# A change to a kernel

A Trainium2 kernel in Tile for eight cores. Each change is traced through the code before it is run; then its result is given, and at the end why.

## The inputs

From the reference program:

~~~python
D_MODEL = 1024
BATCH = 1
SEQ = 256
DEPTH = 2
CTX_LEN = 256
GRID_W = 64
Q_BLOCK = 128
ROPE_BASE = 10000.0
NORM_EPS = 1e-6
MLA_HEADS = 8
MLA_NOPE = 64
MLA_ROPE = 32
MLA_V = 64
Q_LORA = 256
KV_LORA = 128
MLA_WIDTH = MLA_HEADS * MLA_V
CONV_CH = 512
CONV_WIDTH = 31
DIFF_HEADS = 4
DIFF_HD = 64
DIFF_WIDTH = DIFF_HEADS * 2 * DIFF_HD
N_BRANCH = 3
IN_SPLITS = (Q_LORA, KV_LORA, MLA_ROPE, 2 * CONV_CH, DIFF_WIDTH, DIFF_WIDTH, DIFF_WIDTH, N_BRANCH * D_MODEL)
IN_COLS = Q_LORA + KV_LORA + MLA_ROPE + 2 * CONV_CH + 3 * DIFF_WIDTH + N_BRANCH * D_MODEL
N_GROUPS = 4
EXPERTS_PER_GROUP = 8
N_EXPERTS = N_GROUPS * EXPERTS_PER_GROUP
TOP_K_IN_GROUP = 2
EXPERT_FF = 256
kernel_name = 'hybrid_mla_conformer_diffattn_hmoe_block'
~~~

## The kernel

This version passes the check below. Parts that the changes do not touch are left out, as marked.

~~~python
import math
import numpy as np
from concourse import mybir
import concourse.bass as bass
F32 = mybir.dt.float32
BF = mybir.dt.bfloat16
FH = mybir.dt.float16
I32 = mybir.dt.int32
ACT = mybir.ActivationFunctionType
ALU = mybir.AluOpType
AX = mybir.AxisListType
GROUPS = [list(range(8))]
EPS = 1e-6
HS = 1.0 / 16.0
C_GLU, C_DQ, C_DK, C_DV, C_G = 416, 1440, 1952, 2464, 2976
def input_shard_spec():
    ax = ("core_a", "core_b", "hbm")
    return {
        "x": (None, ax, None),
        "ctx": (None, ax, None),
        "w_ada": (None, None, ax),
        "b_ada": (None, ax),
        "w_gate": (None, ax, None, None),
        "w_up": (None, ax, None, None),
        "w_down": (None, ax, None, None),
    }
def _tables():
    tok = np.arange(256)
    row = (tok // 64).astype(np.float32)
    col = (tok % 64).astype(np.float32)
    def ang(rot):
        n = rot // 4
        inv = (np.float32(10000.0) ** (-np.arange(n, dtype=np.float32) / np.float32(n))).astype(np.float32)
        return np.concatenate([row[:, None] * inv, col[:, None] * inv], axis=-1).astype(np.float32)
    a = ang(32).T
    d = ang(64).T
    cosd = np.concatenate([np.cos(d), np.cos(d)], 0)
    sind = np.concatenate([np.sin(d), -np.sin(d)], 0)
    rope_d = np.stack([cosd, sind], 1).astype(np.float32)
    rope_a = np.zeros((48, 2, 256), np.float32)
    rope_a[0:16, 0], rope_a[32:48, 0] = np.cos(a), np.cos(a)
    rope_a[0:16, 1], rope_a[32:48, 1] = np.sin(a), -np.sin(a)
    rope_k = np.zeros((8, 48, 2, 64), np.float32)
    for r in range(8):
        rope_k[r, :, :, 0:32] = rope_a[:, :, r * 32 : (r + 1) * 32]
        rope_k[r, :, 0, 32:64] = 1.0
    sel = np.zeros((8, 32, 4, 128), np.float16)
    for r in range(8):
        for e in range(4):
            sel[r, r * 4 + e, e, :] = 1.0
    return rope_d, rope_a, rope_k, sel
def kernel(tc, ins, outs):
    nc = tc.nc
    V, S, T, PL, SY = nc.vector, nc.scalar, nc.tensor, nc.gpsimd, nc.sync
    pid = nc.sync.partition_id()
    rope_d_np, rope_a_np, rope_k_np, sel_np = _tables()
    import ml_dtypes
    identb_d = nc.inline_tensor(np.eye(128).astype(ml_dtypes.bfloat16))
    roped_d = nc.inline_tensor(rope_d_np)
    ropea_d = nc.inline_tensor(rope_a_np)
    ropek_d = nc.inline_tensor(rope_k_np)
    sel_d = nc.inline_tensor(sel_np)
    from contextlib import ExitStack
    with ExitStack() as st:
        cst = st.enter_context(tc.sbuf_pool(name="cst", bufs=1))
        wp = st.enter_context(tc.sbuf_pool(name="wp", bufs=1))
        wsp = st.enter_context(tc.sbuf_pool(name="wsp", bufs=13))
        fp_ = st.enter_context(tc.sbuf_pool(name="fp", bufs=10))
        hp_ = st.enter_context(tc.sbuf_pool(name="hp", bufs=7))
        g8 = st.enter_context(tc.sbuf_pool(name="g8", bufs=2))
        atp = st.enter_context(tc.sbuf_pool(name="atp", bufs=2))
        class _WK:
            def tile(self, shape, dt, name):
                n = int(np.prod(shape[1:])) * (4 if dt == F32 else 2)
                if n > 1024:
                    return fp_.tile(shape, dt, name=name, tag="f")
                return hp_.tile(shape, dt, name=name, tag="h")
        wk = _WK()
        def stream(shape, src, dep=None):
            t = wsp.tile(shape, BF, name="wst", tag="ws")
            after(SY.dma_start(out=t[:], in_=src), dep)
            return t
        one = st.enter_context(tc.sbuf_pool(name="one", bufs=1))
        sm = st.enter_context(tc.sbuf_pool(name="sm", bufs=3))
        psp = st.enter_context(tc.psum_pool(name="psp", bufs=4))
        psa = st.enter_context(tc.psum_pool(name="psa", bufs=2))
        def ps(shape, dt=F32, name="ps"):
            return psp.tile(shape, dt, name=name, tag="b")
        S.preload_act_table_set("natural_log_exp_and_others")
        def after(ins, dep):
            if dep is not None:
                tc.add_manual_dep(ins.ins, dep.ins.name, mybir.DependencyInfo(mybir.DependencyClass.Sync, mybir.DependencyReason.DATA), reason="paced load")
        def sigmoid(out, x):
            P = x.shape[0]
            V.tensor_scalar(out, x, -44.0, None, op0=ALU.max)
            S.activation(out, out, ACT.Exp, scale=-1.0)
            S.activation(out, out, ACT.Ln, bias=ones[0:P, 0:1])
            S.activation(out, out, ACT.Exp, scale=-1.0)
        def gather(dst, src, pattern):
            with tc.collective(replica_groups=GROUPS, shared_outs=[dst], sems=1) as cc:
                inc = cc.remote_dma_broadcast_einops(dst, src, remote_sem=cc.sems[0], repeat=pattern)
                cc.wait_inc(cc.sems[0], inc, acquire=[dst])
        def a2a(dst, src, pattern):
            with tc.collective(replica_groups=GROUPS, shared_outs=[dst], sems=1) as cc:
                inc = cc.remote_dma_broadcast_einops(dst, src, remote_sem=cc.sems[0], rearrange=pattern)
                cc.wait_inc(cc.sems[0], inc, acquire=[dst])
        xrow = wk.tile([64, 1024], BF, name="xrow")
        rows = cst.tile([128, 128], BF, name="rows")
        rowb = cst.tile([128, 128], BF, name="rowb")
        rows64 = cst.tile([64, 64], BF, name="rows64")
        identb = cst.tile([128, 128], BF, name="identb")
        ident = cst.tile([128, 128], F32, name="ident")
# ... lines 113 to 116 left out
        def addrows(eng, tile, key, ap, at, n, base=0):
            off[key] = base + at
            eng.dma_start(out=tile[at : at + n, :], in_=ap)
        addrows(SY, rows, "c", ins["c"].rearrange("o (k p) -> (o k) p", p=128), 0, 8)
        addrows(S, rows, "cc", ins["c_ctx"].rearrange("(k p) -> k p", p=128), 8, 8)
        SY.dma_start(out=identb[:], in_=identb_d[:, :])
        addrows(S, rows, "bada", ins["b_ada"].rearrange("l (k p) -> (l k) p", p=128), 16, 12)
        addrows(S, rows, "n1", ins["norm1_g"].rearrange("l (k p) -> (l k) p", p=128), 28, 16)
        wada = {}
        def load_ada(l, dep=None):
            wada[l] = [stream([128, 8, 256], ins["w_ada"][l][:, 256 * i : 256 * i + 256].rearrange("(k p) c -> p k c", p=128), dep) for i in range(3)]
        load_ada(0)
        SY.dma_start(out=xrow[0:32, :], in_=ins["x"][0])
        SY.dma_start(out=xrow[32:64, :], in_=ins["ctx"][0])
# ... lines 131 to 139 left out
        identh = cst.tile([128, 128], FH, name="identh")
        V.tensor_copy(identh[:], identb[:])
        V.tensor_copy(ident[:], identb[:])
        ones = cst.tile([128, 128], F32, name="ones")
        V.memset(ones[:], 1.0)
        eps = cst.tile([128, 1], F32, name="eps")
        V.memset(eps[:], EPS)
        vec = cst.tile([128, 256], F32, name="vec")
# ... lines 148 to 151 left out
        cth = cst.tile([128, 16], F32, name="cth")
        sigmoid(cth[:], cc_in)
        V.tensor_tensor(cth[:], cth[:], cc_in, op=ALU.mult)
        cs = cst.tile([128, 8, 2, 2], FH, name="cs")
# ... lines 156 to 159 left out
        V.tensor_tensor(clo, cv, chi, op=ALU.subtract)
# ... lines 161 to 163 left out
        xT = cst.tile([128, 8, 64], F32, name="xT")
        V.tensor_copy(xT[:], xps[:])
        lam_init = [0.8 - 0.6 * math.exp(-0.3 * l) for l in range(2)]
        v64 = cst.tile([64, 64], F32, name="v64")
        nlam = cst.tile([128, 2], F32, name="nlam")
        def late_vectors():
# ... lines 170 to 175 left out
            lamp = cst.tile([64, 4], F32, name="lamp")
            V.tensor_tensor(lamp[:, 0:2], v64[:, 48:50], v64[:, 50:52], op=ALU.mult)
            V.tensor_tensor(lamp[:, 2:4], v64[:, 52:54], v64[:, 54:56], op=ALU.mult)
            lps = ps([128, 4])
            T.matmul(lps[:], ones[0:64, :], lamp[:], start=True, stop=True)
            lame = cst.tile([128, 4], F32, name="lame")
            S.activation(lame[:], lps[:], ACT.Exp)
            V.tensor_tensor(nlam[:], lame[:, 2:4], lame[:, 0:2], op=ALU.subtract)
            for l in range(2):
                V.tensor_scalar(nlam[:, l : l + 1], nlam[:, l : l + 1], -lam_init[l], None, op0=ALU.add)
        ropet = cst.tile([112, 2, 256], F32, name="ropet")
        roped = ropet[0:64]
        ropea = ropet
        ropek = cst.tile([48, 2, 64], F32, name="ropek")
        selh = cst.tile([32, 4, 128], FH, name="selh")
        def load_tables():
            SY.dma_start(out=roped, in_=roped_d[:, :, :])
            SY.dma_start(out=ropea[64:112], in_=ropea_d[:, :, :])
            SY.dma_start(out=ropek[:], in_=ropek_d[bass.ds(pid, 1)].rearrange("o p a t -> (o p) a t"))
            SY.dma_start(out=selh[:], in_=sel_d[bass.ds(pid, 1)].rearrange("o p a t -> (o p) a t"))
        def rsqrt(out, ss, n):
            P = ss.shape[0]
            S.activation(out, ss, ACT.Ln, scale=1.0 / n, bias=eps[0:P])
            S.activation(out, out, ACT.Exp, scale=-0.5)
        def bc(ap, axis, shape):
            return ap.unsqueeze(axis).to_broadcast(shape)
        def ada_layer(l, mid=lambda: None):
            aps = ps([128, 6, 4])
# ... lines 204 to 206 left out
            asb = sm.tile([128, 6, 4], F32, name="asb")
            V.tensor_copy(asb[:], aps[:])
            own = sm.tile([128, 2, 6], F32, name="aown")
            for s in range(2):
                V.tensor_tensor(own[:, s, :], asb[:, :, s], asb[:, :, 2 + s], op=ALU.add)
                o = off["bada"] + l * 6
                V.tensor_tensor(own[:, s, :], own[:, s, :], vec[:, o : o + 6], op=ALU.add)
            allc = one.tile([128, 8, 12], F32, name=f"adag{l}")
            gather(allc[:], own[:].rearrange("p s j -> p (s j)"), "R p f -> S p R f")
            mid()
            ada = one.tile([128, 2, 48], F32, name=f"ada{l}")
# ... lines 218 to 221 left out
            for nm, q, g in (("1", 1, "n1"), ("2", 4, "n2")):
                sc = one.tile([128, 2, 8], F32, name=f"sc{l}{nm}")
# ... lines 224 to 227 left out
            return res
        def kst(ap, ns):
            return ap[:, 0:ns, :].rearrange("p s k -> p k s").unsqueeze(3).to_broadcast([128, 8, ns, 32])
        def norm_mod(xt, n, ns, sc, sh, name):
            sq = wk.tile([128, 8, n], F32, name="sq")
            S.activation(sq[:], xt, ACT.Square)
            sps = ps([128, n])
            for k in range(8):
                T.matmul(sps[:], ones[:], sq[:, k, :], start=(k == 0), stop=(k == 7))
            r = sm.tile([128, n], F32, name="rn")
            rsqrt(r[:], sps[:], 1024)
            h = wk.tile([128, 8, n], F32, name="h")
            V.tensor_tensor(h[:], xt, bc(r[:], 1, [128, 8, n]), op=ALU.mult)
            hv = h[:].rearrange("p k (s j) -> p k s j", s=ns)
            V.tensor_tensor(hv, hv, kst(sc, ns), op=ALU.mult)
            V.tensor_tensor(hv, hv, kst(sh, ns), op=ALU.add)
            return h
        def split(hi, lo, src, eng=None):
            S.copy(hi, src)
            V.tensor_tensor(lo, src, hi, op=ALU.subtract)
        W = [dict(), dict()]
        krw = [cst.tile([128, 8, 48], BF, name=f"krw{l}") for l in range(2)]
        uqw = [cst.tile([128, 2, 112], BF, name=f"uqw{l}") for l in range(2)]
        for t_ in krw + uqw:
            V.memset(t_[:], 0.0)
        def load_proj(l):
# ... lines 254 to 256 left out
            w["s"] = wp.tile([128, 8, 416], BF, name="w_s")
# ... lines 258 to 261 left out
            w["glu"] = wp.tile([128, 8, 128], BF, name="w_glu")
            SY.dma_start(out=w["glu"][:, :, 0:64], in_=kp(wi[:, bass.ds(pid * 64 + C_GLU, 64)]))
            SY.dma_start(out=w["glu"][:, :, 64:128], in_=kp(wi[:, bass.ds(pid * 64 + (C_GLU + 512), 64)]))
            w["qk"] = wp.tile([128, 8, 128], BF, name="w_qk")
            SY.dma_start(out=w["qk"][:, :, 0:64], in_=kp(wi[:, bass.ds(pid * 64 + C_DQ, 64)]))
            SY.dma_start(out=w["qk"][:, :, 64:128], in_=kp(wi[:, bass.ds(pid * 64 + C_DK, 64)]))
            w["dv"] = wp.tile([128, 8, 128], BF, name="w_dv")
# ... lines 269 to 273 left out
            w["ukv"] = wp.tile([128, 128], BF, name="w_ukv")
            SY.dma_start(out=w["ukv"][:], in_=ins["w_ukv"][l][:, bass.ds(pid * 128, 128)])
            cw = wp.tile([31, 128], BF, name="w_cv")
# ... lines 277 to 279 left out
            w["gt"] = wp.tile([128, 8, 384], BF, name="w_gt")
            SY.dma_start(out=w["gt"][:], in_=kp(wi[:, bass.ds(pid * 384 + C_G, 384)]))
        def build_diag(l):
            w = W[l]
            cw = w["cw"]
            cps = ps([128, 32], BF)
            T.transpose(cps[:, 0:31], cw[:], identb[0:31, 0:31])
            cwt = wp.tile([128, 31], F32, name="cwt")
            V.tensor_copy(cwt[:], cps[:, 0:31])
            dg = wp.tile([128, 31, 128], BF, name="dg")
            for t in range(31):
                V.tensor_scalar(dg[:, t, :], identb[:], cwt[:, t : t + 1], None, op0=ALU.mult)
            w["dg"] = dg
        def load_tail(l, dep=None):
            w = W[l]
            w["o"] = []
            for k in ("w_o_conv", "w_o_mla", "w_o_diff"):
                for i in range(2):
                    w["o"].append(stream([128, 2, 1024], ins[k][l][256 * i : 256 * i + 256].rearrange("(k p) c -> p k c", p=128), dep))
            w["out"] = [stream([128, 2, 1024], ins["w_out"][l][256 * i : 256 * i + 256].rearrange("(k p) c -> p k c", p=128), dep) for i in range(4)]
            wr = wp.tile([128, 8, 36], BF, name="w_r")
            SY.dma_start(out=wr[:, :, 0:4], in_=ins["w_rg"][l].rearrange("(k p) c -> p k c", p=128))
            SY.dma_start(out=wr[:, :, 4:36], in_=ins["w_re"][l].rearrange("(k p) c -> p k c", p=128))
            w["r"] = wp.tile([128, 8, 36], F32, name="w_rf")
            S.copy(w["r"][:], wr[:])
            br = wp.tile([1, 36], BF, name="b_r")
            SY.dma_start(out=br[:, 0:4], in_=ins["b_rg"][l : l + 1, :])
            SY.dma_start(out=br[:, 4:36], in_=ins["b_re"][l : l + 1, :])
            w["br"] = wp.tile([1, 36], F32, name="b_rf")
            S.copy(w["br"][:], br[:])
        def load_moe(l, dep=None):
            w = W[l]
            w["g"], w["u"], w["d"] = [], [], []
            for e in range(4):
                w["g"].append(stream([128, 8, 256], ins["w_gate"][l, e].rearrange("(k p) c -> p k c", p=128), dep))
                w["u"].append(stream([128, 8, 256], ins["w_up"][l, e].rearrange("(k p) c -> p k c", p=128), dep))
            for e in range(4):
                w["d"].append(stream([128, 2, 1024], ins["w_down"][l, e].rearrange("(k p) c -> p k c", p=128), dep))
        krown = cst.tile([128, 2, 4, 64], FH, name="cown0")
        krown1 = cst.tile([128, 2, 4, 64], FH, name="cown1")
        cown = [krown, krown1]
        for t_ in cown:
            V.memset(t_[:], 0.0)
        t2k = cst.tile([48, 64], F32, name="t2k")
        V.memset(t2k[:], 0.0)
        t2a = cst.tile([112, 256], F32, name="t2a")
        V.memset(t2a[:], 0.0)
        def layer(l, xt, ada, after_h, hook):
            ns = 2 if l == 0 else 1
            To = 32 * ns
            w = W[l]
            h = norm_mod(xt, 64, 2, ada["sc1"], ada["sh1"], "h")
            hown = wk.tile([128, 2, 8, 64], FH, name="hown")
            split(hown[:, 0], hown[:, 1], h[:])
            hG = one.tile([128, 8, 2, 8, 64], FH, name="hG", tag="g16")
            gather(hG[:].rearrange("p r a k t -> p r (a k t)"), hown[:].rearrange("p a k t -> p (a k t)"), "R p f -> S p R f")
            cps = ps([128, 4, 64])
            for c in range(4):
                m = 128 if c < 3 else 48
                for i in range(16):
                    k, a = i // 2, i % 2
                    lw = w["s"][:, k, c * 128 : c * 128 + 128] if c < 3 else w["kr"][:, k, :]
                    T.matmul(cps[0:m, c, :], lw, hown[:, a, k, :], start=(i == 0), stop=(i == 15))
            csq = wk.tile([128, 3, 64], F32, name="csq")
# ... lines 344 to 348 left out
            rr = sm.tile([128, 128], F32, name="rr")
            rsqrt(rr[:, 0:64], ssp[:, 0, :], 256)
            rsqrt(rr[:, 64:128], ssp[:, 1, :], 128)
            cn = wk.tile([128, 4, 64], F32, name="cn")
# ... lines 353 to 363 left out
            cG = g8.tile([128, 8, 2, 4, 64], FH, name="cG", tag="g8")
# ... lines 365 to 371 left out
            dq = wk.tile([64, 2, 256], F32, name="dq")
            dk = wk.tile([64, 2, 256], F32, name="dk")
            for dst, b in ((dq, 0), (dk, 64)):
# ... lines 375 to 378 left out
                t2 = wk.tile([64, 256], F32, name="t2d")
# ... lines 380 to 383 left out
            dv = wk.tile([128, 4, 128], F32, name="dv")
# ... lines 385 to 388 left out
            dvt = wk.tile([128, 2, 256], F32, name="dvt")
# ... lines 390 to 399 left out
            sg = wk.tile([64, 8, 64], F32, name="sg")
            sigmoid(sg[:], gps[64:128])
            uu = wk.tile([64, 8, 64], F32, name="uu")
# ... lines 403 to 410 left out
            aq = wk.tile([112, 2, 256], F32, name="aq")
            ak = wk.tile([112, 2, 256], F32, name="ak")
# ... lines 413 to 421 left out
            avt = wk.tile([128, 2, 256], F32, name="avt")
# ... lines 423 to 427 left out
            av = wk.tile([128, 4, 64], F32, name="av")
            V.tensor_copy(av[:], avps[:])
            def scores(q, k, scale, s, i):
                k0 = 0 if s == 0 else 256
                nk = 512 - k0
                sp = psa.tile([128, 512], F32, name="sp", tag="sp")
                T.matmul(sp[:, 0:nk], q[:, s, 128 * i : 128 * i + 128], k[:].rearrange("p s t -> p (s t)")[:, k0:512], start=True, stop=True)
                mx = sm.tile([128, 1], F32, name="mx")
                V.tensor_reduce(mx[:], sp[:, 0:nk], axis=AX.X, op=ALU.max)
                V.tensor_scalar(mx[:], mx[:], -scale, None, op0=ALU.mult)
                pr = atp.tile([128, 512], F32, name="pr")
                rs = sm.tile([128, 1], F32, name="rs")
                S.activation(pr[:, 0:nk], sp[:, 0:nk], ACT.Exp, bias=mx[:], scale=scale, accum_out=rs[:])
                V.reciprocal(rs[:], rs[:])
                dgm = atp.tile([128, 128], F32, name="dgm")
                V.tensor_scalar(dgm[:], ident[:], rs[:], None, op0=ALU.mult)
                return pr, dgm
            def mix(pr, dgm, v, d, s, i, dst):
                kts = list(range(0 if s == 0 else 2, 4))
                nn = len(kts)
                tp = psa.tile([128, 4, 128], F32, name="tp", tag="tp")
                for n in range(nn):
                    T.matmul(tp[:, n, :], pr[:, 128 * n : 128 * n + 128], dgm[:], start=True, stop=True)
                pt = atp.tile([128, 4, 128], F32, name="pt")
                (S.copy if i else V.tensor_copy)(pt[:, 0:nn, :], tp[:, 0:nn, :])
                op = ps([d, 128])
                for n, kt in enumerate(kts):
                    T.matmul(op[:], v[:, kt, :], pt[:, n, :], start=(n == 0), stop=(n == nn - 1))
                V.tensor_copy(dst[:, 4 * i : 4 * i + 4, 32 * s : 32 * s + 32], op[:].rearrange("p (r j) -> p r j", j=32))
            sbd = one.tile([128, 8, To], F32, name="sbd")
            sba = one.tile([64, 8, To], F32, name="sba")
            rbd = one.tile([128, 8, To], F32, name="rbd")
            rba = one.tile([64, 8, To], F32, name="rba")
# ... lines 461 to 468 left out
            def flush():
                (q, k, v, d, scale, s, i, dst), pr, dgm = pend.pop(0)
                mix(pr, dgm, v, d, s, i, dst)
                if s == ns - 1 and i == 1:
                    a2a(rbd[:] if d == 128 else rba[:], dst[:], "R p S f -> S p R f")
# ... lines 474 to 481 left out
            up = one.tile([128, 2, 286], FH, name="upad")
            V.memset(up[:], 0.0)
            nt = 256 if l == 0 else 128
            if l == 0:
                for s in range(2):
# ... lines 487 to 491 left out
                    if s == 1:
                        h0 = wk.tile([64, 8, 32], FH, name="uh0")
# ... lines 494 to 496 left out
            else:
                uhl = wk.tile([64, 2, 256], FH, name="uhl")
# ... lines 499 to 501 left out
                V.tensor_copy(hi, src)
                V.tensor_tensor(lo, src, hi, op=ALU.subtract)
                V.tensor_copy(up[0:64, :, 15:158], uhl[:, :, 0:143])
                V.tensor_copy(up[64:128, :, 0:143], uhl[:, :, 113:256])
# ... lines 506 to 509 left out
            sbc = one.tile([64, 8, To], F32, name="sbc")
            if l == 0:
                for s in range(2):
                    S.activation(sbc[:, :, 32 * s : 32 * s + 32], vps[64 * s : 64 * s + 64, :].rearrange("p (r j) -> p r j", j=32), ACT.Copy)
            else:
                for s in range(2):
                    S.activation(sbc[:, 4 * s : 4 * s + 4, :], vps[64 * s : 64 * s + 64, 0:128].rearrange("p (r j) -> p r j", j=32), ACT.Copy)
            rbc = one.tile([64, 8, To], F32, name="rbc")
            a2a(rbc[:], sbc[:], "R p S f -> S p R f")
            sbg = one.tile([128, 8, 3, To], F32, name="sbg")
            rbg = one.tile([128, 8, 3, To], F32, name="rbg")
            for c in range(3):
                gp = ps([128, 8, To])
                np_ = 2 if l == 0 else 1
                for i in range(8 * np_):
                    k, a = i // np_, i % np_
                    T.matmul(gp[:], w["gt"][:, k, 128 * c : 128 * c + 128], hG[:, :, a, k, 0:To], start=(i == 0), stop=(i == 8 * np_ - 1))
                gt = wk.tile([128, 8, To], F32, name="gt")
                V.tensor_scalar(gt[:], gp[:], -44.0, None, op0=ALU.max)
                S.activation(gt[:], gt[:], ACT.Exp, scale=-1.0)
                S.activation(gt[:], gt[:], ACT.Ln, bias=ones[:, 0:1])
                S.activation(sbg[:, :, c, :], gt[:], ACT.Exp, scale=-1.0)
            a2a(rbg[:].rearrange("p r c t -> p r (c t)"), sbg[:].rearrange("p r c t -> p r (c t)"), "R p S f -> S p R f")
            hook()
            bcv = lambda i: v64[:, 16 * i + 8 * l : 16 * i + 8 * l + 8].unsqueeze(2).to_broadcast([64, 8, To])
            cu = wk.tile([64, 8, To], F32, name="cu")
            V.tensor_tensor(cu[:], rbc[:], bcv(0), op=ALU.add)
            cq2 = wk.tile([64, 8, To], F32, name="cq2")
# ... lines 538 to 543 left out
            mean = sm.tile([64, To], F32, name="mean")
            V.tensor_scalar(mean[:], lnp[:, 0, :], 1.0 / 512, None, op0=ALU.mult)
            m2 = sm.tile([64, To], F32, name="m2")
            V.tensor_tensor(m2[:], mean[:], mean[:], op=ALU.mult)
            var = sm.tile([64, To], F32, name="var")
            V.scalar_tensor_tensor(var[:], lnp[:, 1, :], 1.0 / 512, m2[:], op0=ALU.mult, op1=ALU.subtract)
            V.tensor_scalar(var[:], var[:], 0.0, None, op0=ALU.max)
            rl = sm.tile([64, To], F32, name="rl")
# ... lines 552 to 556 left out
            ct = wk.tile([64, 8, To], F32, name="ct")
            sigmoid(ct[:], cu[:])
            V.tensor_tensor(ct[:], ct[:], cu[:], op=ALU.mult)
            ob = one.tile([128, 2, 12, To], FH, name="ob")
            def put(src, c0):
                hi0 = wk.tile([64, 8, To], FH, name="phi")
                V.tensor_copy(hi0[:], src)
                for b in range(2):
                    sv = src.rearrange("p (c b) t -> p c b t", b=2)[:, :, b, :]
                    hv = hi0[:].rearrange("p (c b) t -> p c b t", b=2)[:, :, b, :]
                    S.copy(ob[64 * b : 64 * b + 64, 0, c0 : c0 + 4, :], sv)
                    V.tensor_tensor(ob[64 * b : 64 * b + 64, 1, c0 : c0 + 4, :], sv, hv, op=ALU.subtract)
            put(ct[:], 0)
            dd = wk.tile([128, 4, To], F32, name="dd")
            rv = rbd[:].rearrange("p (h m) t -> p h m t", m=2)
            V.scalar_tensor_tensor(dd[:], rv[:, :, 1, :], nlam[:, l : l + 1], rv[:, :, 0, :], op0=ALU.mult, op1=ALU.add)
            d2 = wk.tile([128, 4, To], F32, name="d2")
# ... lines 574 to 576 left out
            rd = wk.tile([128, 4 * To], F32, name="rd")
            rsqrt(rd[:], dps[:], 128)
            sg_ = sm.tile([128, 1], F32, name="subg")
# ... lines 580 to 583 left out
            yb = wk.tile([128, 8, To], F32, name="yb")
            for b, gi in ((0, 1), (1, 0), (2, 2)):
# ... lines 586 to 593 left out
                else:
                    yt = wk.tile([128, 8, To], F32, name="yt")
                    V.tensor_tensor(yt[:], yp[:], gv, op=ALU.mult)
                    V.tensor_tensor(yb[:], yb[:], yt[:], op=ALU.add)
            yh = wk.tile([128, 2, 8, To], FH, name="yh")
            split(yh[:, 0], yh[:, 1], yb[:])
            op_ = ps([128, 8, To])
            for m in range(8):
# ... lines 602 to 604 left out
            x1 = one.tile([128, 8, To], F32, name="x1")
            x1v = x1[:].rearrange("p k (s j) -> p k s j", s=ns)
            V.tensor_tensor(x1v, op_[:].rearrange("p k (s j) -> p k s j", s=ns), kst(ada["g1"], ns), op=ALU.mult)
            V.tensor_tensor(x1[:], x1[:], xt[:, :, 0:To], op=ALU.add)
            h2 = norm_mod(x1[:], To, ns, ada["sc2"], ada["sh2"], "h2")
            h2h = wk.tile([128, 8, To], FH, name="h2h")
            S.copy(h2h[:], h2[:])
            h2G = g8.tile([128, 8, 8, To], FH, name="h2G", tag="g8")
            gather(h2G[:].rearrange("p r k t -> p r (k t)"), h2h[:].rearrange("p k t -> p (k t)"), "R p f -> S p R f")
            lp = ps([To, 36])
            for k in range(8):
                T.matmul(lp[:], h2[:, k, :], w["r"][:, k, :], start=(k == 0), stop=False)
            T.matmul(lp[:], ones[0:1, 0:To], w["br"][:], start=False, stop=True)
            lg = sm.tile([To, 36], F32, name="lg")
            V.tensor_copy(lg[:], lp[:])
            gm = sm.tile([To, 1], F32, name="gm")
            V.tensor_reduce(gm[:], lg[:, 0:4], axis=AX.X, op=ALU.max)
            ngm = sm.tile([To, 1], F32, name="ngm")
            V.tensor_scalar(ngm[:], gm[:], -1.0, None, op0=ALU.mult)
            ge = sm.tile([To, 4], F32, name="ge")
            gs = sm.tile([To, 1], F32, name="gs")
            S.activation(ge[:], lg[:, 0:4], ACT.Exp, bias=ngm[:], accum_out=gs[:])
            oh = sm.tile([To, 4], F32, name="oh")
            V.tensor_scalar(oh[:], lg[:, 0:4], gm[:], None, op0=ALU.is_ge)
            V.tensor_scalar(oh[:], oh[:], 1.0, 1.0e30, op0=ALU.subtract, op1=ALU.mult)
            em = sm.tile([To, 32], F32, name="em")
            V.tensor_tensor(em[:].rearrange("p (g e) -> p g e", g=4), lg[:, 4:36].rearrange("p (g e) -> p g e", g=4), oh[:].unsqueeze(2).to_broadcast([To, 4, 8]), op=ALU.add)
            m8 = sm.tile([To, 8], F32, name="m8")
            V.max(m8[:], em[:])
            nm1 = sm.tile([To, 1], F32, name="nm1")
            V.tensor_scalar(nm1[:], m8[:, 0:1], -1.0, None, op0=ALU.mult)
            ee = sm.tile([To, 32], F32, name="ee")
            S.activation(ee[:], em[:], ACT.Exp, bias=nm1[:])
            V.scalar_tensor_tensor(ee[:], em[:], m8[:, 1:2], ee[:], op0=ALU.is_ge, op1=ALU.mult)
            es = sm.tile([To, 1], F32, name="es")
            V.tensor_reduce(es[:], ee[:], axis=AX.X, op=ALU.add)
            V.tensor_tensor(es[:], es[:], gs[:], op=ALU.mult)
            V.reciprocal(es[:], es[:])
            cb = sm.tile([To, 32], F32, name="cb")
            V.tensor_scalar(cb[:], ee[:], es[:], HS, op0=ALU.mult, op1=ALU.mult)
            cbp = ps([32, To])
            T.transpose(cbp[:], cb[:], ident[0:To, 0:To])
            cbT = wk.tile([32, To], FH, name="cbT")
            V.tensor_copy(cbT[:], cbp[:])
            cbG = wk.tile([32, 8, To], FH, name="cbG")
            gather(cbG[:], cbT[:], "R p f -> S p R f")
            hid = g8.tile([128, 8, 8, To], FH, name="hid", tag="g8")
            for e in range(4):
                bp = ps([128, 8, To])
                T.matmul(bp[:], selh[:, e, :], cbG[:], start=True, stop=True)
                bcs = wk.tile([128, 8, To], F32, name="bcs")
                S.copy(bcs[:], bp[:])
                for f in range(2):
                    ap_ = ps([128, 8, To])
                    for k in range(8):
                        T.matmul(ap_[:], w["g"][e][:, k, 128 * f : 128 * f + 128], h2G[:, :, k, :], start=(k == 0), stop=(k == 7))
                    up_ = ps([128, 8, To])
                    for k in range(8):
                        T.matmul(up_[:], w["u"][e][:, k, 128 * f : 128 * f + 128], h2G[:, :, k, :], start=(k == 0), stop=(k == 7))
                    sl = wk.tile([128, 8, To], F32, name="sl")
                    sigmoid(sl[:], ap_[:])
                    V.tensor_tensor(sl[:], sl[:], ap_[:], op=ALU.mult)
                    V.tensor_tensor(sl[:], sl[:], up_[:], op=ALU.mult)
                    V.tensor_tensor(hid[:, 2 * e + f], sl[:], bcs[:], op=ALU.mult)
            sby = g8.tile([128, 8, 8, To], FH, name="sby", tag="g8")
            rby = one.tile([128, 8, 8, To], FH, name="rby", tag="g16")
            for m in range(8):
                yp = ps([128, 8, To])
                for i in range(8):
                    T.matmul(yp[:], w["d"][i // 2][:, i % 2, 128 * m : 128 * m + 128], hid[:, i], start=(i == 0), stop=(i == 7))
                (V.tensor_copy if m % 2 else S.copy)(sby[:, :, m, :], yp[:])
            a2a(rby[:].rearrange("p r m t -> p r (m t)"), sby[:].rearrange("p r m t -> p r (m t)"), "R p S f -> S p R f")
            zp = ps([128, 8, To])
            for r in range(8):
                T.matmul(zp[:], identh[:], rby[:, r], start=(r == 0), stop=(r == 7))
            z = wk.tile([128, 8, To], F32, name="z")
            zv = z[:].rearrange("p k (s j) -> p k s j", s=ns)
            V.scalar_tensor_tensor(z[:], zp[:], 1.0 / HS, x1[:], op0=ALU.mult, op1=ALU.bypass) if False else V.tensor_scalar(z[:], zp[:], 1.0 / HS, None, op0=ALU.mult)
            V.tensor_tensor(zv, zv, kst(ada["g2"], ns), op=ALU.mult)
            x2 = one.tile([128, 8, To], F32, name=f"x2_{l}")
            V.tensor_tensor(x2[:], z[:], x1[:], op=ALU.add)
            return x2
        load_proj(0)
        load_tables()
        ada0 = ada_layer(0, late_vectors)
        def after_h0(dep):
            load_tail(0, dep)
            load_moe(0, dep)
            load_ada(1, dep)
        ada1 = []
        def hook0():
            load_proj(1)
        x2 = layer(0, xT[:], ada0, after_h0, hook0)
        ada1 = ada_layer(1)
        def after_h1(dep):
            load_tail(1, dep)
            load_moe(1, dep)
        x4 = layer(1, x2[:], ada1, after_h1, lambda: None)
        sq = wk.tile([128, 8, 32], F32, name="sq")
# ... lines 704 to 707 left out
        r = sm.tile([128, 32], F32, name="rn")
        rsqrt(r[:], sps[:], 1024)
        fh = wk.tile([128, 8, 32], F32, name="fh")
        V.tensor_tensor(fh[:], x4[:], bc(r[:], 1, [128, 8, 32]), op=ALU.mult)
        V.tensor_tensor(fh[:], fh[:], vec[:, off["fin"] : off["fin"] + 8].unsqueeze(2).to_broadcast([128, 8, 32]), op=ALU.mult)
        fo = wk.tile([32, 1024], BF, name="fo")
# ... lines 714 to 718 left out
        fG = one.tile([32, 8, 1024], BF, name="fG", tag="g16")
        gather(fG[:], fo[:], "R p f -> S p R f")
        SY.dma_start(out=outs[0][0].rearrange("(r p) d -> p r d", p=32), in_=fG[:])
~~~

## The check

Each version is built for the chip and then run in the instruction-level simulator with its race detector on. The run must end, and the outputs must be finite and agree with the reference within bounds. A version can fail by a data race, a semaphore race, a deadlock, NaN or inf, wrong values, a read of memory that it has not written, or a refusal by the build. The simulator fills memory that was never written with NaN and refuses most reads of bytes that still belong to an earlier tile. Tile gives a tile its slot at its first write; tiles of one tag take their slots in the order in which the code first writes them, while other ready work may be reordered; a deadlock over slots is found when the kernel is built.

## Change 1, to the kernel above

~~~diff
--- before.py
+++ after.py
@@ -12,6 +12,8 @@
 GROUPS = [list(range(8))]
 EPS = 1e-6
 HS = 1.0 / 16.0
+BIG = 1000.0
+CAP = (16, 12)
 C_GLU, C_DQ, C_DK, C_DV, C_G = 416, 1440, 1952, 2464, 2976
 def input_shard_spec():
     ax = ("core_a", "core_b", "hbm")
@@ -20,9 +22,6 @@
         "ctx": (None, ax, None),
         "w_ada": (None, None, ax),
         "b_ada": (None, ax),
-        "w_gate": (None, ax, None, None),
-        "w_up": (None, ax, None, None),
-        "w_down": (None, ax, None, None),
     }
 def _tables():
     tok = np.arange(256)
@@ -44,30 +43,30 @@
     for r in range(8):
         rope_k[r, :, :, 0:32] = rope_a[:, :, r * 32 : (r + 1) * 32]
         rope_k[r, :, 0, 32:64] = 1.0
-    sel = np.zeros((8, 32, 4, 128), np.float16)
-    for r in range(8):
-        for e in range(4):
-            sel[r, r * 4 + e, e, :] = 1.0
-    return rope_d, rope_a, rope_k, sel
+    disp = np.zeros((64, 112), np.float32)
+    disp[:, 0:64] = np.triu(np.ones((64, 64)), 1)
+    disp[:, 64:80] = np.arange(16) - BIG
+    disp[:, 80:112] = np.arange(32)
+    return rope_d, rope_a, rope_k, disp
 def kernel(tc, ins, outs):
     nc = tc.nc
     V, S, T, PL, SY = nc.vector, nc.scalar, nc.tensor, nc.gpsimd, nc.sync
     pid = nc.sync.partition_id()
-    rope_d_np, rope_a_np, rope_k_np, sel_np = _tables()
+    rope_d_np, rope_a_np, rope_k_np, disp_np = _tables()
     import ml_dtypes
     identb_d = nc.inline_tensor(np.eye(128).astype(ml_dtypes.bfloat16))
     roped_d = nc.inline_tensor(rope_d_np)
     ropea_d = nc.inline_tensor(rope_a_np)
     ropek_d = nc.inline_tensor(rope_k_np)
-    sel_d = nc.inline_tensor(sel_np)
+    disp_d = nc.inline_tensor(disp_np)
     from contextlib import ExitStack
     with ExitStack() as st:
         cst = st.enter_context(tc.sbuf_pool(name="cst", bufs=1))
         wp = st.enter_context(tc.sbuf_pool(name="wp", bufs=1))
         wsp = st.enter_context(tc.sbuf_pool(name="wsp", bufs=13))
         fp_ = st.enter_context(tc.sbuf_pool(name="fp", bufs=10))
-        hp_ = st.enter_context(tc.sbuf_pool(name="hp", bufs=7))
-        g8 = st.enter_context(tc.sbuf_pool(name="g8", bufs=2))
+        hp_ = st.enter_context(tc.sbuf_pool(name="hp", bufs=5))
+        g8 = st.enter_context(tc.sbuf_pool(name="g8", bufs=4))
         atp = st.enter_context(tc.sbuf_pool(name="atp", bufs=2))
         class _WK:
             def tile(self, shape, dt, name):
@@ -81,7 +80,7 @@
             after(SY.dma_start(out=t[:], in_=src), dep)
             return t
         one = st.enter_context(tc.sbuf_pool(name="one", bufs=1))
-        sm = st.enter_context(tc.sbuf_pool(name="sm", bufs=3))
+        sm = st.enter_context(tc.sbuf_pool(name="sm", bufs=2))
         psp = st.enter_context(tc.psum_pool(name="psp", bufs=4))
         psa = st.enter_context(tc.psum_pool(name="psa", bufs=2))
         def ps(shape, dt=F32, name="ps"):
@@ -100,9 +99,9 @@
             with tc.collective(replica_groups=GROUPS, shared_outs=[dst], sems=1) as cc:
                 inc = cc.remote_dma_broadcast_einops(dst, src, remote_sem=cc.sems[0], repeat=pattern)
                 cc.wait_inc(cc.sems[0], inc, acquire=[dst])
-        def a2a(dst, src, pattern):
+        def a2a(dst, src, pattern, sizes=None):
             with tc.collective(replica_groups=GROUPS, shared_outs=[dst], sems=1) as cc:
-                inc = cc.remote_dma_broadcast_einops(dst, src, remote_sem=cc.sems[0], rearrange=pattern)
+                inc = cc.remote_dma_broadcast_einops(dst, src, remote_sem=cc.sems[0], rearrange=pattern, sizes=sizes)
                 cc.wait_inc(cc.sems[0], inc, acquire=[dst])
         xrow = wk.tile([64, 1024], BF, name="xrow")
         rows = cst.tile([128, 128], BF, name="rows")
@@ -187,12 +186,12 @@
         roped = ropet[0:64]
         ropea = ropet
         ropek = cst.tile([48, 2, 64], F32, name="ropek")
-        selh = cst.tile([32, 4, 128], FH, name="selh")
+        disp = cst.tile([64, 112], F32, name="disp")
         def load_tables():
             SY.dma_start(out=roped, in_=roped_d[:, :, :])
             SY.dma_start(out=ropea[64:112], in_=ropea_d[:, :, :])
             SY.dma_start(out=ropek[:], in_=ropek_d[bass.ds(pid, 1)].rearrange("o p a t -> (o p) a t"))
-            SY.dma_start(out=selh[:], in_=sel_d[bass.ds(pid, 1)].rearrange("o p a t -> (o p) a t"))
+            SY.dma_start(out=disp[:], in_=disp_d[:, :])
         def rsqrt(out, ss, n):
             P = ss.shape[0]
             S.activation(out, ss, ACT.Ln, scale=1.0 / n, bias=eps[0:P])
@@ -311,10 +310,10 @@
             w = W[l]
             w["g"], w["u"], w["d"] = [], [], []
             for e in range(4):
-                w["g"].append(stream([128, 8, 256], ins["w_gate"][l, e].rearrange("(k p) c -> p k c", p=128), dep))
-                w["u"].append(stream([128, 8, 256], ins["w_up"][l, e].rearrange("(k p) c -> p k c", p=128), dep))
+                w["g"].append(stream([128, 8, 256], ins["w_gate"][l][bass.ds(pid * 4 + e, 1)].rearrange("o (k p) c -> p (o k) c", p=128), dep))
+                w["u"].append(stream([128, 8, 256], ins["w_up"][l][bass.ds(pid * 4 + e, 1)].rearrange("o (k p) c -> p (o k) c", p=128), dep))
             for e in range(4):
-                w["d"].append(stream([128, 2, 1024], ins["w_down"][l, e].rearrange("(k p) c -> p k c", p=128), dep))
+                w["d"].append(stream([128, 2, 1024], ins["w_down"][l][bass.ds(pid * 4 + e, 1)].rearrange("o (k p) c -> p (o k) c", p=128), dep))
         krown = cst.tile([128, 2, 4, 64], FH, name="cown0")
         krown1 = cst.tile([128, 2, 4, 64], FH, name="cown1")
         cown = [krown, krown1]
@@ -324,6 +323,55 @@
         V.memset(t2k[:], 0.0)
         t2a = cst.tile([112, 256], F32, name="t2a")
         V.memset(t2a[:], 0.0)
+        ovc = cst.tile([128, 128], F32, name="ovc")
+        def overflow(l, ns, To, ovi, ov, h2, x1, ada):
+            wb = g8.tile([128, 3072], BF, name="ovwb", tag="g8")
+            zb = g8.tile([128, 2048], F32, name="ovzb", tag="g8")
+            za = [zb[0:To, 512 * q : 512 * q + 512] for q in range(2)]
+            zo = zb[:, 1024 : 1024 + 8 * To].rearrange("p (k t) -> p k t", k=8)
+            hh = zb[:, 1536 : 1536 + 8 * To].bitcast(FH).rearrange("p (a k t) -> p a k t", a=2, k=8)
+            ho = ovc[:, 0:To]
+            hs = ovc[:, 64 : 64 + To].bitcast(FH).rearrange("p (a t) -> p a t", a=2)
+            _, (flag,) = nc.values_load_multi_w_load_instructions(ovi[0:1, 0:1], min_val=0, max_val=2048)
+            with tc.If(flag > 0):
+                split(hh[:, 0], hh[:, 1], h2[:])
+                cnt = sm.tile([To, 1], F32, name="cnt")
+                V.memset(cnt[:], 0.0)
+                for t_ in za:
+                    V.memset(t_, 0.0)
+                with tc.For_i(0, 32) as i:
+                    oh_ = sm.tile([To, 32], F32, name="oh_")
+                    V.tensor_scalar(oh_[:], disp[0:To, 80:112], cnt[:], None, op0=ALU.is_equal)
+                    V.tensor_tensor(oh_[:], oh_[:], ov[:], op=ALU.mult)
+                    wc = sm.tile([To, 1], F32, name="wc")
+                    V.tensor_reduce(wc[:], oh_[:], axis=AX.X, op=ALU.add)
+                    V.tensor_scalar(cnt[:], cnt[:], 1.0, None, op0=ALU.add)
+                    for f in range(2):
+                        gu = []
+                        for j, nm in enumerate(("w_gate", "w_up")):
+                            wt = wb[:, 1024 * j : 1024 * j + 1024].rearrange("p (k c) -> p k c", k=8)
+                            SY.dma_start(out=wt, in_=ins[nm][l][bass.ds(i, 1)][:, :, 128 * f : 128 * f + 128].rearrange("o (k p) c -> p (o k) c", p=128))
+                            gu.append(wt)
+                        wd = wb[:, 2048:3072]
+                        SY.dma_start(out=wd, in_=ins["w_down"][l][bass.ds(i, 1)][:, 128 * f : 128 * f + 128, :].rearrange("o p c -> (o p) c"))
+                        ap_ = ps([128, 2, To])
+                        for j in range(2):
+                            for n in range(16):
+                                T.matmul(ap_[:, j, :], gu[j][:, n // 2, :], hh[:, n % 2, n // 2, :], start=(n == 0), stop=(n == 15))
+                        sigmoid(ho, ap_[:, 0, :])
+                        V.tensor_tensor(ho, ho, ap_[:, 0, :], op=ALU.mult)
+                        V.scalar_tensor_tensor(ho, ho, HS, ap_[:, 1, :], op0=ALU.mult, op1=ALU.mult)
+                        split(hs[:, 0], hs[:, 1], ho)
+                        for q in range(2):
+                            yp = ps([To, 512])
+                            for a in range(2):
+                                T.matmul(yp[:], hs[:, a, :], wd[:, 512 * q : 512 * q + 512], start=(a == 0), stop=(a == 1))
+                            V.scalar_tensor_tensor(za[q], yp[:], wc[:], za[q], op0=ALU.mult, op1=ALU.add)
+                zt = ps([128, 8, To])
+                for k in range(8):
+                    T.transpose(zt[:, k, :], za[k // 4][:, 128 * (k % 4) : 128 * (k % 4) + 128], ident[0:To, 0:To])
+                V.tensor_tensor(zo.rearrange("p k (s j) -> p k s j", s=ns), zt[:].rearrange("p k (s j) -> p k s j", s=ns), kst(ada["g2"], ns), op=ALU.mult)
+                V.tensor_tensor(x1[:], x1[:], zo, op=ALU.add)
         def layer(l, xt, ada, after_h, hook):
             ns = 2 if l == 0 else 1
             To = 32 * ns
@@ -516,8 +564,8 @@
                     S.activation(sbc[:, 4 * s : 4 * s + 4, :], vps[64 * s : 64 * s + 64, 0:128].rearrange("p (r j) -> p r j", j=32), ACT.Copy)
             rbc = one.tile([64, 8, To], F32, name="rbc")
             a2a(rbc[:], sbc[:], "R p S f -> S p R f")
-            sbg = one.tile([128, 8, 3, To], F32, name="sbg")
-            rbg = one.tile([128, 8, 3, To], F32, name="rbg")
+            sbg = g8.tile([128, 8, 3, To], F32, name="sbg", tag="g8")
+            rbg = g8.tile([128, 8, 3, To], F32, name="rbg", tag="g8")
             for c in range(3):
                 gp = ps([128, 8, To])
                 np_ = 2 if l == 0 else 1
@@ -607,10 +655,17 @@
             V.tensor_tensor(x1v, op_[:].rearrange("p k (s j) -> p k s j", s=ns), kst(ada["g1"], ns), op=ALU.mult)
             V.tensor_tensor(x1[:], x1[:], xt[:, :, 0:To], op=ALU.add)
             h2 = norm_mod(x1[:], To, ns, ada["sc2"], ada["sh2"], "h2")
-            h2h = wk.tile([128, 8, To], FH, name="h2h")
-            S.copy(h2h[:], h2[:])
-            h2G = g8.tile([128, 8, 8, To], FH, name="h2G", tag="g8")
-            gather(h2G[:].rearrange("p r k t -> p r (k t)"), h2h[:].rearrange("p k t -> p (k t)"), "R p f -> S p R f")
+            C = CAP[l]
+            NA = 2 if l == 0 else 1
+            YD, yid = (F32, ident) if l == 0 else (FH, identh)
+            h2t = [wk.tile([To, 1024], FH, name=f"h2t{a}") for a in range(NA)]
+            for i in range(2):
+                tq = ps([To, 512])
+                for k in range(4):
+                    T.transpose(tq[:, 128 * k : 128 * k + 128], h2[:, 4 * i + k, :], ident[:])
+                S.copy(h2t[0][:, 512 * i : 512 * i + 512], tq[:])
+                if NA == 2:
+                    V.tensor_tensor(h2t[1][:, 512 * i : 512 * i + 512], tq[:], h2t[0][:, 512 * i : 512 * i + 512], op=ALU.subtract)
             lp = ps([To, 36])
             for k in range(8):
                 T.matmul(lp[:], h2[:, k, :], w["r"][:, k, :], start=(k == 0), stop=False)
@@ -633,6 +688,24 @@
             V.max(m8[:], em[:])
             nm1 = sm.tile([To, 1], F32, name="nm1")
             V.tensor_scalar(nm1[:], m8[:, 0:1], -1.0, None, op0=ALU.mult)
+            mk = sm.tile([To, 32], F32, name="mk")
+            V.tensor_scalar(mk[:], em[:], m8[:, 1:2], None, op0=ALU.is_ge)
+            pos = ps([To, 32])
+            T.matmul(pos[:], disp[0:To, 0:To], mk[:], start=True, stop=True)
+            pm = sm.tile([To, 32], F32, name="pm")
+            V.scalar_tensor_tensor(pm[:], mk[:], -BIG, pos[:], op0=ALU.mult, op1=ALU.add)
+            G = wk.tile([To, 32, C], FH, name="G")
+            V.tensor_tensor(G[:], bc(pm[:], 2, [To, 32, C]), bc(disp[0:To, 64 : 64 + C], 1, [To, 32, C]), op=ALU.is_equal)
+            rx = one.tile([128, 2, 8, 4 * NA, 4 * C], FH, name="rx", tag="g16")
+            for hf in range(2):
+                sbx = g8.tile([128, 8, 4 * NA, 4 * C], FH, name="sbx", tag="g8")
+                for kk in range(4):
+                    for a in range(NA):
+                        xp = ps([128, 8, 4 * C])
+                        k = 4 * hf + kk
+                        T.matmul(xp[:], h2t[a][:, 128 * k : 128 * k + 128], G[:].rearrange("p e c -> p (e c)"), start=True, stop=True)
+                        (S.copy if (kk + a) % 2 else V.tensor_copy)(sbx[:, :, kk * NA + a, :], xp[:])
+                a2a(rx[:, hf].rearrange("p r j c -> p r (j c)"), sbx[:].rearrange("p r j c -> p r (j c)"), "R p S f -> S p R f")
             ee = sm.tile([To, 32], F32, name="ee")
             S.activation(ee[:], em[:], ACT.Exp, bias=nm1[:])
             V.scalar_tensor_tensor(ee[:], em[:], m8[:, 1:2], ee[:], op0=ALU.is_ge, op1=ALU.mult)
@@ -641,46 +714,61 @@
             V.tensor_tensor(es[:], es[:], gs[:], op=ALU.mult)
             V.reciprocal(es[:], es[:])
             cb = sm.tile([To, 32], F32, name="cb")
-            V.tensor_scalar(cb[:], ee[:], es[:], HS, op0=ALU.mult, op1=ALU.mult)
-            cbp = ps([32, To])
-            T.transpose(cbp[:], cb[:], ident[0:To, 0:To])
-            cbT = wk.tile([32, To], FH, name="cbT")
-            V.tensor_copy(cbT[:], cbp[:])
-            cbG = wk.tile([32, 8, To], FH, name="cbG")
-            gather(cbG[:], cbT[:], "R p f -> S p R f")
-            hid = g8.tile([128, 8, 8, To], FH, name="hid", tag="g8")
+            V.tensor_scalar(cb[:], ee[:], es[:], 1.0 / HS, op0=ALU.mult, op1=ALU.mult)
+            Gw = wk.tile([To, 4, 8, C], F32, name="Gw") if l == 0 else wk.tile([To, 4, 8, C], FH, name="Gw")
+            V.tensor_tensor(Gw[:].rearrange("p e r c -> p r e c"), G[:].rearrange("p (r e) c -> p r e c", e=4), cb[:].rearrange("p (r e) -> p r e", e=4).unsqueeze(3).to_broadcast([To, 8, 4, C]), op=ALU.mult)
+            gtp = ps([8 * C, 4, To], YD)
             for e in range(4):
-                bp = ps([128, 8, To])
-                T.matmul(bp[:], selh[:, e, :], cbG[:], start=True, stop=True)
-                bcs = wk.tile([128, 8, To], F32, name="bcs")
-                S.copy(bcs[:], bp[:])
-                for f in range(2):
-                    ap_ = ps([128, 8, To])
-                    for k in range(8):
-                        T.matmul(ap_[:], w["g"][e][:, k, 128 * f : 128 * f + 128], h2G[:, :, k, :], start=(k == 0), stop=(k == 7))
-                    up_ = ps([128, 8, To])
-                    for k in range(8):
-                        T.matmul(up_[:], w["u"][e][:, k, 128 * f : 128 * f + 128], h2G[:, :, k, :], start=(k == 0), stop=(k == 7))
-                    sl = wk.tile([128, 8, To], F32, name="sl")
-                    sigmoid(sl[:], ap_[:])
-                    V.tensor_tensor(sl[:], sl[:], ap_[:], op=ALU.mult)
-                    V.tensor_tensor(sl[:], sl[:], up_[:], op=ALU.mult)
-                    V.tensor_tensor(hid[:, 2 * e + f], sl[:], bcs[:], op=ALU.mult)
-            sby = g8.tile([128, 8, 8, To], FH, name="sby", tag="g8")
-            rby = one.tile([128, 8, 8, To], FH, name="rby", tag="g16")
+                T.transpose(gtp[:, e, :], Gw[:, e].rearrange("p r c -> p (r c)"), yid[0:To, 0:To])
+            GwT = wk.tile([8 * C, 4, To], YD, name="GwT")
+            V.tensor_copy(GwT[:], gtp[:])
+            ov = sm.tile([To, 32], F32, name="ov")
+            V.scalar_tensor_tensor(ov[:], pos[:], float(C), mk[:], op0=ALU.is_ge, op1=ALU.mult)
+            ovn = sm.tile([To, 1], F32, name="ovn")
+            V.tensor_reduce(ovn[:], ov[:], axis=AX.X, op=ALU.add)
+            V.tensor_tensor(ov[:], ov[:], cb[:], op=ALU.mult)
+            ovp = ps([1, 1])
+            T.matmul(ovp[:], ovn[:], ones[0:To, 0:1], start=True, stop=True)
+            ovi = sm.tile([1, 1], I32, name="ovi")
+            V.tensor_copy(ovi[:], ovp[:])
+            overflow(l, ns, To, ovi, ov, h2, x1, ada)
+            def hidden(out, x, u):
+                sigmoid(out, x)
+                V.tensor_tensor(out, out, x, op=ALU.mult)
+                V.scalar_tensor_tensor(out, out, HS, u, op0=ALU.mult, op1=ALU.mult)
+            rby = []
+            for e in range(4):
+                if e % 2 == 0:
+                    sby = g8.tile([8 * C, 2, 1024], YD, name="sby", tag="g8")
+                ap_ = ps([128, 4, 8 * C])
+                for j in range(4):
+                    wt = w["g" if j < 2 else "u"][e]
+                    for i in range(8 * NA):
+                        k, a = i // NA, i % NA
+                        T.matmul(ap_[:, j, :], wt[:, k, 128 * (j % 2) : 128 * (j % 2) + 128], rx[:, k // 4, :, (k % 4) * NA + a, C * e : C * e + C], start=(i == 0), stop=(i == 8 * NA - 1))
+                hid = wk.tile([128, NA, 2, 8 * C], FH, name="hid")
+                hf_ = wk.tile([128, 2, 8 * C], F32, name="hf_")
+                hidden(hf_[:], ap_[:, 0:2, :], ap_[:, 2:4, :])
+                S.copy(hid[:, 0], hf_[:])
+                if NA == 2:
+                    V.tensor_tensor(hid[:, 1], hf_[:], hid[:, 0], op=ALU.subtract)
+                for q in range(2):
+                    yp = ps([8 * C, 512])
+                    for i in range(2 * NA):
+                        f, a = i // NA, i % NA
+                        T.matmul(yp[:], hid[:, a, f, :], w["d"][e][:, f, 512 * q : 512 * q + 512], start=(i == 0), stop=(i == 2 * NA - 1))
+                    (S.copy if q else V.tensor_copy)(sby[:, e % 2, 512 * q : 512 * q + 512], yp[:])
+                if e % 2 == 1:
+                    rb = g8.tile([8 * C, 2, 1024], YD, name="rby", tag="g8")
+                    a2a(rb[:].rearrange("p e d -> p (e d)"), sby[:].rearrange("p e d -> p (e d)"), "R (S c) f -> S (R c) f", {"c": C})
+                    rby.append(rb)
+            zp = ps([128, 8, To])
             for m in range(8):
-                yp = ps([128, 8, To])
-                for i in range(8):
-                    T.matmul(yp[:], w["d"][i // 2][:, i % 2, 128 * m : 128 * m + 128], hid[:, i], start=(i == 0), stop=(i == 7))
-                (V.tensor_copy if m % 2 else S.copy)(sby[:, :, m, :], yp[:])
-            a2a(rby[:].rearrange("p r m t -> p r (m t)"), sby[:].rearrange("p r m t -> p r (m t)"), "R p S f -> S p R f")
-            zp = ps([128, 8, To])
-            for r in range(8):
-                T.matmul(zp[:], identh[:], rby[:, r], start=(r == 0), stop=(r == 7))
+                for e in range(4):
+                    T.matmul(zp[:, m, :], rby[e // 2][:, e % 2, 128 * m : 128 * m + 128], GwT[:, e, :], start=(e == 0), stop=(e == 3))
             z = wk.tile([128, 8, To], F32, name="z")
             zv = z[:].rearrange("p k (s j) -> p k s j", s=ns)
-            V.scalar_tensor_tensor(z[:], zp[:], 1.0 / HS, x1[:], op0=ALU.mult, op1=ALU.bypass) if False else V.tensor_scalar(z[:], zp[:], 1.0 / HS, None, op0=ALU.mult)
-            V.tensor_tensor(zv, zv, kst(ada["g2"], ns), op=ALU.mult)
+            V.tensor_tensor(zv, zp[:].rearrange("p k (s j) -> p k s j", s=ns), kst(ada["g2"], ns), op=ALU.mult)
             x2 = one.tile([128, 8, To], F32, name=f"x2_{l}")
             V.tensor_tensor(x2[:], z[:], x1[:], op=ALU.add)
             return x2
~~~

### Trace

**Step 1. Hunks in order.**
- Constants: `BIG`, `CAP = (16, 12)`. The shard spec loses `w_gate/w_up/w_down`, so each core holds all 32 experts.
- `sel` becomes `disp` [64,112]: strict upper triangle, `arange(16) - BIG`, `arange(32)`.
- Pools: `hp` 7→5, `g8` 2→4, `sm` 3→2.
- `a2a` gains `sizes`.
- `load_moe` indexes `pid * 4 + e`.
- New `ovc` and `overflow`, with `tc.If` and `tc.For_i`.
- `sbg`/`rbg` move from `one` to tag `g8`.
- h2 gather is replaced by token-major `h2t`, `G`, `sbx`, `rx` (tag `g16`).
- Experts and combine are rewritten: `Gw`, `GwT`, `hid`, `sby`, `rby`, `zp`.

Left-out lines: `ada_layer`, `late_vectors`, `load_proj`, `scores` in part, and some gating lines; nothing is guessed of them.

**Step 2. Space.** Does the growth fit? `g8` largest tile: `sbx` 8*8*64*2 = 8192 B; `ovzb` 2048*4 = 8192; `sby` 2*1024*4 = 8192. Two more slots add 16384 B. Removed: `sbg` and `rbg`, 2*6144 = 12288; two `hp` slots, 2048; `selh` 1024. Added: `disp` 448 and `ovc` 512. That is about +1984 B. `sm` gains eight small tags, near 1.3 KB over two buffers, and loses the third buffer of all its older tags: `rr` 512, `rn` 256, `mean`, `m2`, `var`, `rl` 256 each, and more, so over 2 KB. The total hardly moves.

**Step 3. `disp` and positions.** `pos` = `disp[0:To,0:To]`.T @ `mk`, so pos[m,e] = sum over k<m of mk[k,e]: an exclusive count. Chosen tokens give pm = pos − 1000, matched against c − 1000; token 0 gives −1000, slot 0. Unchosen tokens give pm ≥ 0, matching nothing. For layer 1, the 32x32 corner is still strictly upper. All integers are exact in fp32. `pos` ≥ C leaves `G` zero, and `ov` records it. Closed by `op=ALU.is_equal`.

**Step 4. Dispatch shapes.** Layer 0: `xp` is [128,8,64] F32, 2048 B, one bank; rhs `G` is [64,512]; lhsT `h2t[a][:,128k..]` is [64,128]. Output and rhs differ in number of dims but not in count or order; no printed line rejects that. `sbx[:, :, kk*NA+a, :]` covers j = 0..7 over kk 0..3, a 0..1, all written. Layer 1: j = 0..3, 4C = 48, 384 columns. After the exchange, `rx[:, k//4, r, (k%4)*NA+a, C*e..]` holds source core r's tokens for local expert e. First trip k=0,a=0 → hf 0, j 0; last k=7,a=1 → hf 1, j 7. Destination r owns experts 4r..4r+3, agreeing with `bass.ds(pid * 4 + e, 1)`. Unfilled slots are zeros produced by the matmul, not unwritten bytes.

**Step 5. Experts and PSUM.** `ap_` [128,4,8C]: 2048 B or 1536 B. Groups j run one after another; a `first_mm` clears the bank's bits but not data, as the Trainium skill's PSUM page states, and group j is finished before j+1 starts. `zp` follows the same pattern across m. `hidden` reads one PSUM operand per Vector instruction (`x`, then `u`). `yp` [8C,512] takes lhsT `hid[:, a, f, :]` and rhs `w["d"][e][:, f, ...]`, whose shape [128,2,1024] comes from `(o k)` = 2. `pos` stays live over the `xp` tiles, leaving three of four banks to rotate; `ov` reads it with no new bank needed first.

**Step 6. Return trip.** `sby` row (S c) goes to core S at row (R c): layer 0 16-row pieces, layer 1 12-row. `GwT` row is (r c), where `Gw` is [To, e, r, c] with r the owning core. Both use owner-major order, so `zp[:, m, :]` sums matching rows over e = 0..3. Scales: `cb` × 16, hidden × 1/16, and `z` no longer multiplies by 16. Consistent. Layer 1 `gtp` is FH [96,4,32]: unit-step even runs on word boundaries, the form the Trainium skill says lands correctly for 2-byte transposes.

**Step 7. Slots of `g8`.** First writes: cG, sbg, rbg, sbx, sbx, zb, wb, sby, rby, sby, rby. `sbx` 0 takes the fourth slot or an earlier freed one; rbg's reads precede x1. wb and zb need sbx released, which needs only its send. Then sby0, rby0 follow, then sby1 and rby1; wb, zb are freed by the end of the `If`. Held to the end: rby0 and rby1 only. No cycle.

**Step 8. Tag `h` with five.** Layer 1 has [128,8,32] F32 = 1024 B tiles here. MoE: `h2`, `G`, `Gw`, `GwT` make four; `h2` ends with `overflow`, `G` with the product that forms `Gw`, and `Gw` with the transposes. Then `GwT` plus two pairs of `hid`/`hf_` make five. Before that: `cu`, `cq2`, `ct`, `phi`, `dd`, `d2`, `rd`, `yb`, `yt`, `yh` are short-lived. The printed lines show no order needing a sixth at once.

**Step 9. Overflow body.** Views of `zb`: `za` 0–1023, `zo` 1024–1535, `hh` 1536–2047 bitcast to 1024 fp16 = 2*8*64. `ovc`: `ho` 0–63, `hs` 64–127 as 128 fp16. No overlap. Trip 0: cnt 0 picks column 0, wc = ov[:,0]; trip 31: cnt 31 picks column 31, matching `bass.ds(i, 1)`. `za` is zeroed before the loop, and `x1` is updated before `x2` reads it. `ovi` is written before the flag load. Nothing outside the `If` reads wb or zb, so an untaken branch leaves no unwritten read. No collective sits inside, so differing flags between cores cannot block a peer.

**Step 10. Streams across the `If`.** `wst` has 13 slots. Before the block 3 + 10 are released, while `load_moe` and `load_ada(1)` ask 12 + 3 = 15. Two of layer 1's ada loads must therefore follow the release of MoE weights, which comes after the `If`, although their code precedes it. Does that cycle? Only if nothing may move past the block. The block is scheduled as one unit that outside instructions may not enter; it does not depend on those loads, so they can follow it. What remains is a possibility in the builder, not shown by a line.

**Step 11. Neighbours and removed waits.** Removed gathers of `h2h` and `cbT` take their waits along, and their readers are gone too. `rx` in `g16` follows `hG`, last read by the gating matmuls; its two halves each carry an acquire through `rx[:, hf]`. `ovi` conversion reads PSUM on Vector, which is legal. Each new matmul pairs F32 with F32 or two 16-bit types.

**Step 12. Weighing.** No certain fault was found. The riskiest new access is the runtime-conditional block: its flag load, loop and the loads in step 10, with a build-time deadlock or refusal as the likeliest failure. For data, the riskiest is the row order of `rby` against `GwT`, closed by `"R (S c) f -> S (R c) f"`. The forecast is a pass.

Verdict before the run: it passes the check (chance of passing: 66 in 100).

### Result

The version passed the check.

## Why change 1 passed

A near version deadlocked:

~~~text
concourse.bass_interp.DeadlockException: Deadlock detected!
Tile ovh_3320 (needed by I-3319, BassTileConditionalBlock from kernel.py::328) is waiting for a slot of tag 'h' of pool 'hp' (bufs=5); only 2 of that tag's slots are held (by GwT_3294, h_3190), but this control-flow block can't start until as many are free as its body uses.
If the tiles on a line above must be live at the same time, raise bufs= for their tag or give some of them another tag.
Core 0, ins I-3475, InstMatmult from kernel.py::745 deadlocked waiting for instruction I-3462, InstMatmult from kernel.py::368 to start in instruction I-3475
[cut]
~~~

From that version to this one:

~~~diff
--- before.py
+++ after.py
@@ -324,14 +324,20 @@
         t2a = cst.tile([112, 256], F32, name="t2a")
         V.memset(t2a[:], 0.0)
+        ovc = cst.tile([128, 128], F32, name="ovc")
         def overflow(l, ns, To, ovi, ov, h2, x1, ada):
+            wb = g8.tile([128, 3072], BF, name="ovwb", tag="g8")
+            zb = g8.tile([128, 2048], F32, name="ovzb", tag="g8")
+            za = [zb[0:To, 512 * q : 512 * q + 512] for q in range(2)]
+            zo = zb[:, 1024 : 1024 + 8 * To].rearrange("p (k t) -> p k t", k=8)
+            hh = zb[:, 1536 : 1536 + 8 * To].bitcast(FH).rearrange("p (a k t) -> p a k t", a=2, k=8)
+            ho = ovc[:, 0:To]
+            hs = ovc[:, 64 : 64 + To].bitcast(FH).rearrange("p (a t) -> p a t", a=2)
             _, (flag,) = nc.values_load_multi_w_load_instructions(ovi[0:1, 0:1], min_val=0, max_val=2048)
             with tc.If(flag > 0):
-                hh = wk.tile([128, 2, 8, To], FH, name="ovh")
                 split(hh[:, 0], hh[:, 1], h2[:])
                 cnt = sm.tile([To, 1], F32, name="cnt")
                 V.memset(cnt[:], 0.0)
-                za = [wk.tile([To, 512], F32, name=f"za{q}") for q in range(2)]
                 for t_ in za:
-                    V.memset(t_[:], 0.0)
+                    V.memset(t_, 0.0)
                 with tc.For_i(0, 32) as i:
                     oh_ = sm.tile([To, 32], F32, name="oh_")
@@ -343,31 +349,28 @@
                     for f in range(2):
                         gu = []
-                        for nm in ("w_gate", "w_up"):
-                            wt = wk.tile([128, 8, 128], BF, name="ovw")
-                            SY.dma_start(out=wt[:], in_=ins[nm][l][bass.ds(i, 1)][:, :, 128 * f : 128 * f + 128].rearrange("o (k p) c -> p (o k) c", p=128))
+                        for j, nm in enumerate(("w_gate", "w_up")):
+                            wt = wb[:, 1024 * j : 1024 * j + 1024].rearrange("p (k c) -> p k c", k=8)
+                            SY.dma_start(out=wt, in_=ins[nm][l][bass.ds(i, 1)][:, :, 128 * f : 128 * f + 128].rearrange("o (k p) c -> p (o k) c", p=128))
                             gu.append(wt)
-                        wd = wk.tile([128, 1024], BF, name="ovd")
-                        SY.dma_start(out=wd[:], in_=ins["w_down"][l][bass.ds(i, 1)][:, 128 * f : 128 * f + 128, :].rearrange("o p c -> (o p) c"))
+                        wd = wb[:, 2048:3072]
+                        SY.dma_start(out=wd, in_=ins["w_down"][l][bass.ds(i, 1)][:, 128 * f : 128 * f + 128, :].rearrange("o p c -> (o p) c"))
                         ap_ = ps([128, 2, To])
                         for j in range(2):
                             for n in range(16):
                                 T.matmul(ap_[:, j, :], gu[j][:, n // 2, :], hh[:, n % 2, n // 2, :], start=(n == 0), stop=(n == 15))
-                        ho = wk.tile([128, To], F32, name="ovo")
-                        sigmoid(ho[:], ap_[:, 0, :])
-                        V.tensor_tensor(ho[:], ho[:], ap_[:, 0, :], op=ALU.mult)
-                        V.scalar_tensor_tensor(ho[:], ho[:], HS, ap_[:, 1, :], op0=ALU.mult, op1=ALU.mult)
-                        hs = wk.tile([128, 2, To], FH, name="ovs")
-                        split(hs[:, 0], hs[:, 1], ho[:])
+                        sigmoid(ho, ap_[:, 0, :])
+                        V.tensor_tensor(ho, ho, ap_[:, 0, :], op=ALU.mult)
+                        V.scalar_tensor_tensor(ho, ho, HS, ap_[:, 1, :], op0=ALU.mult, op1=ALU.mult)
+                        split(hs[:, 0], hs[:, 1], ho)
                         for q in range(2):
                             yp = ps([To, 512])
                             for a in range(2):
                                 T.matmul(yp[:], hs[:, a, :], wd[:, 512 * q : 512 * q + 512], start=(a == 0), stop=(a == 1))
-                            V.scalar_tensor_tensor(za[q][:], yp[:], wc[:], za[q][:], op0=ALU.mult, op1=ALU.add)
+                            V.scalar_tensor_tensor(za[q], yp[:], wc[:], za[q], op0=ALU.mult, op1=ALU.add)
                 zt = ps([128, 8, To])
                 for k in range(8):
                     T.transpose(zt[:, k, :], za[k // 4][:, 128 * (k % 4) : 128 * (k % 4) + 128], ident[0:To, 0:To])
-                zo = wk.tile([128, 8, To], F32, name="zo")
-                V.tensor_tensor(zo[:].rearrange("p k (s j) -> p k s j", s=ns), zt[:].rearrange("p k (s j) -> p k s j", s=ns), kst(ada["g2"], ns), op=ALU.mult)
-                V.tensor_tensor(x1[:], x1[:], zo[:], op=ALU.add)
+                V.tensor_tensor(zo.rearrange("p k (s j) -> p k s j", s=ns), zt[:].rearrange("p k (s j) -> p k s j", s=ns), kst(ada["g2"], ns), op=ALU.mult)
+                V.tensor_tensor(x1[:], x1[:], zo, op=ALU.add)
         def layer(l, xt, ada, after_h, hook):
             ns = 2 if l == 0 else 1
~~~

The riskiest place is entry into `tc.If(flag > 0)`. The rule comes from the message: a control-flow block "can't start until as many are free as its body uses".

In layer 1, To = 32. In the near version `ovh` and `zo` are 1024 B and `ovo` and `ovs` 128 B, so by `if n > 1024` all four go to tag `h`. Of `bufs=5`, two are held: `GwT_3294`, read by the `zp` matmuls after the block, and `h_3190`, which is `h2` (a `norm_mod` tile `h` falls to this tag only at 32 columns) and which `split(hh[:, 0], hh[:, 1], h2[:])` reads inside the block. Three are free. The body writes six such tiles, because `ovo` and `ovs` are made once for each `f`; the message gives no count, but it shows that the body uses more than three slots. Neither holder can end before the block does, hence the deadlock, found while building.

In layer 0 only `ovo` and `ovs` fall to `h`.

This version asks for no `h` or `f` slot in the body. `wb` and `zb`, of tag `g8` with four slots, carry weights, `za`, `zo` and `hh`, and `ovc` carries `ho` and `hs`. At entry the earlier `g8` tiles are at most two `sbx` whose sends may be pending; `sbg` and `rbg` are finished, so two slots can be had. The body writes seven PSUM tiles (two `ap_`, four `yp` and `zt`) in turn over four banks, and all four can be free at entry, because `pos`, `gtp` and `ovp` have their last reads before the block.

On a chip. No chip run of this version is shown, and a pass in the simulator leaves that open.

The trace in hindsight. The forecast was right, but the deciding rule was never stated. Step 8 counts `h` tiles outside the block and step 7 counts `g8` slots; neither asks what the block must find free at entry.

Step 7 is false in "wb and zb need sbx released": the two `sbx` hold two of four slots, and the other two come from tiles already read, such as `sbg` and `rbg`. Step 1 names `scores` among the functions with left-out lines, but it is printed whole.

The byte sum of 1984 in step 2, the 15 loads against 13 slots in step 10 and the view ranges in step 9 recount correctly. Step 10 ended on a guess about the builder; the pass settles that no slot deadlock arises there. Whether the taken arm ran is not shown, so step 9's arithmetic rests on the code alone.

To carry over. When tiles are written inside a Tile `If` or loop block, count per tag, for each layer's shapes, the tiles the body writes and the slots left free by tiles the body reads or that are read after it; where a tile that the body does not use stays live across the block, the tiles the body writes must not outnumber the free slots.
